# A change to a kernel

A Trainium2 kernel in Tile. Each change is traced through the code before it is run; then its result is given, and at the end why.

## The inputs

From the reference program:

~~~python
D_MODEL = 2048
BATCH = 1
SEQ = 256
DEPTH = 2
CHUNK = 64
Q_BLOCK = 128
HEAD_DIM = 128
EPS = 1e-6
A_HEADS = 6
A_DIM = A_HEADS * HEAD_DIM
B_HEADS = 6
B_Q_LORA = 512
B_KV_LORA = 256
B_NOPE = 128
B_ROPE = 64
B_V = 128
B_DIM = B_HEADS * B_V
ROPE_THETA = 10000.0
C_HEADS = 4
C_QK = 64
C_V = 2 * C_QK
C_DIM = C_HEADS * C_V
REL_BUCKETS = 32
REL_MAX_DIST = 128
D_MIX = A_DIM + B_DIM + C_DIM
IN_SIZES = (A_DIM, A_DIM, A_DIM, A_HEADS, A_DIM,
            B_Q_LORA, B_KV_LORA, B_ROPE, B_DIM,
            2 * C_HEADS * C_QK, 2 * C_HEADS * C_QK, C_DIM, C_DIM)
IN_OFFSETS = tuple(int(v) for v in np.cumsum(IN_SIZES)[:-1])
N_IN = int(sum(IN_SIZES))
DEPTH_2 = 1
HEAD_DIM_2 = 64
D_MIX_2 = D_MODEL
N_HEADS_A = (D_MIX_2 // 2) // HEAD_DIM_2
N_KV_A = N_HEADS_A // 4
WINDOW = 128
N_PREV_A = WINDOW // CHUNK
N_HEADS_B = (D_MIX_2 // 2) // HEAD_DIM_2
N_PREV_B = 8
REL_CLIP = 128
N_REL = 2 * REL_CLIP + 1
DA_Q = N_HEADS_A * HEAD_DIM_2
DA_KV = N_KV_A * HEAD_DIM_2
def setup_inputs(seed=0):
    out = dict(first_inputs(seed))
    for name, value in second_inputs(seed + 1).items():
        if name != "x":
            out[name + "_2"] = value
    return out
def setup_inputs(seed=0):
    import zlib
    import numpy as np
    out = dict(_drawn_inputs(seed))
    spreads = {}
    factors = {'norm_g': 3.295,
     'mla_q_norm_g': 8.0,
     'mla_kv_norm_g': 8.0,
     'lambda_q1': 4.225,
     'lambda_q2': 3.047,
     'lambda_k2': 3.991,
     'diff_subln_g': 7.998,
     'g_mix_2': 7.823,
     'sinks_a_2': 4.769,
     'rel_bias_b_2': 2.917,
     'g_out_a_2': 7.029,
     'g_out_b_2': 8.0,
     'g_ffn_2': 5.356,
     'b_router_group_2': 8.0,
     'b_router_expert_2': 6.731,
     'g_final_2': 8.435,
     'b_ada_final_2': 2.886}
    for name, (base, spread) in spreads.items():
        noise = np.random.default_rng([zlib.crc32(name.encode()), seed]).standard_normal(out[name].shape)
        drawn = base * np.exp(spread * noise) if base else spread * noise
        out[name] = __import__('jax').numpy.asarray(drawn.astype(out[name].dtype))
    for name, factor in factors.items():
        out[name] = (out[name] * factor).astype(out[name].dtype)
    return out
~~~

## The kernel

This version passes the check below. Parts that the changes do not touch are left out, as marked.

~~~python
import math
from contextlib import ExitStack, nullcontext
import numpy as np
import concourse.bass as bass
import concourse.tile as tile
from concourse import mybir
from concourse.bass import ds
F32 = mybir.dt.float32
F32R = mybir.dt.float32r
BF16 = mybir.dt.bfloat16
I32 = mybir.dt.int32
AF = mybir.ActivationFunctionType
# ... lines 13 to 16 left out
P = 128
D = 2048
KT = 16
S = 256
# ... lines 21 to 25 left out
CAP = 32
NQ = P // CAP
CONST_COLS = {}
def _t5_bucket(rel):
    n = np.abs(rel)
    nf = np.maximum(n, 1).astype(np.float32)
    large = 8 + (np.log(nf / np.float32(8)) / np.float32(math.log(16.0)) * np.float32(8)).astype(np.int32)
    large = np.minimum(large, 15)
    return (rel > 0).astype(np.int32) * 16 + np.where(n < 8, n, large)
def make_consts():
# ... lines 36 to 55 left out
    parts["iota"] = np.tile(1.0 + np.arange(CAP, dtype=np.float32)[None, :], (P, 1))
# ... lines 57 to 69 left out
             "absm", "iota", "down32", "stri"]
    parts = {n: parts[n] for n in order}
    off = 0
    cols = {}
    for n, v in parts.items():
        cols[n] = (off, v.shape[1])
        off += v.shape[1]
    return np.ascontiguousarray(np.concatenate(list(parts.values()), 1)), cols
CONST, COLS = make_consts()
def tile_kernel(tc, a, out, dbg=None):
    nc = tc.nc
    es = ExitStack()
    V = nc.vector
    A = nc.scalar
    G = nc.gpsimd
    T = nc.tensor
    cp = es.enter_context(tc.tile_pool(name="cp", bufs=1))
    big = es.enter_context(tc.tile_pool(name="big", bufs=1))
    wk = es.enter_context(tc.tile_pool(name="wk", bufs=2))
    sm = es.enter_context(tc.tile_pool(name="sm", bufs=4))
    pa = es.enter_context(tc.tile_pool(name="pa", bufs=2, space=PSUM))
    pss = es.enter_context(tc.tile_pool(name="pss", bufs=2, space=PSUM))
    pt = es.enter_context(tc.tile_pool(name="pt", bufs=2, space=PSUM))
    dr = es.enter_context(tc.tile_pool(name="dr", bufs=1, space=DRAM))
    def dump(name, ap):
        if dbg is not None and name in dbg:
            nc.sync.dma_start(dbg[name], ap)
    def rawt(shape, name):
        return big.tile(shape, F32, tag="raw", bufs=8, name=name)
    def pslot(shape, dt, name):
        return big.tile(shape, dt, tag="p", bufs=7, name=name)
    def small(n, name):
        return sm.tile([P, n], F32, tag=f"s{n}", name=name)
    cnt = [0]
    def uid(s):
        cnt[0] += 1
        return f"{s}{cnt[0]}"
    def wload(w, k0, nk, n0, n, name):
        t = rawt([P, nk, n], name)
        nc.sync.dma_start(t, w[k0 * P : (k0 + nk) * P, n0 : n0 + n].rearrange("(k p) n -> p k n", p=P))
        return t
    def consts(names, extra=0):
        n = sum(COLS[nm][1] for nm in names)
        t = big.tile([P, n + extra], F32, tag="kk", bufs=1, name=uid("kk"))
        c0 = COLS[names[0]][0]
        nc.sync.dma_start(t[:, 0:n], a["const"][:, c0 : c0 + n])
        r, o = [], 0
        for nm in names:
            w = COLS[nm][1]
            r.append(t[:, o : o + w])
            o += w
        return r + ([t[:, o:]] if extra else [])
    x = big.tile([P, 2, D], F32, name="xres")
    xin = a["x"][0].rearrange("(b p) d -> p b d", p=P)
    def load_x(s):
        nc.sync.dma_start(x[:, :, 512 * s : 512 * s + 512], xin[:, :, 512 * s : 512 * s + 512])
    load_x(0)
# ... lines 127 to 137 left out
    def pcols(group, name, queue):
        rows = wk.tile([P, P], F32, tag="stage", bufs=3, name="rows_" + name)
        n_all = 0
        for nm in group:
            src = a[nm]
            flat = src if len(src.shape) == 1 else src.rearrange("l d -> (l d)")
            n = flat.shape[0] // P
# ... lines 145 to 148 left out
        ps = pt.tile([P, 512], F32, tag="tp", name="ps_" + name)
# ... lines 150 to 178 left out
        ps = pt.tile([P, 512], F32, tag="tp", name=f"ps_{name}")
# ... lines 180 to 186 left out
    def bands(t, h0, queue, name):
        bias = pslot([P, 4, 384], F32, name)
        for dst, c0, n in ((bias[:, :, 128:384], 0, 256), (bias[:, :, 0:128], 128, 128)):
            for i in range(4):
                queue.dma_start(dst[:, i], bass.AP(tensor=t.tensor, offset=t[h0 + i, 0, 127 + c0].offset,
                                                   ap=[[368, 8], [383, 16], [1, n]]))
        for c0 in (64, 320):
            G.memset(bias[0:64, :, c0 : c0 + 64], NEG)
# ... lines 195 to 208 left out
        ps = pt.tile([P, 512], F32, tag="tp", name="rbT")
# ... lines 210 to 218 left out
    def wsplit(view, name, n):
        t = big.tile([P, 2, 2, 512], F32R, tag="hl", bufs=3, name=name)
        split(t[:, 0, :, :n], t[:, 1, :, :n], view)
        return t
    PASS = ((0, 0), (0, 1), (1, 0))
    def tb_ops(n, bank=0):
        return [("T", P * i, P, bank + i // 2, 256 * (i % 2)) for i in range(n)]
    def nb_ops(c, m):
        return [("N", c, m, tb, 0, tb) for tb in range(2)]
    def mm(acc, started, w, xk, ops, last):
        for op in ops:
            kind, c, m, b, o = op[:5]
            for j, (u, v) in enumerate(PASS):
                st = b not in started
                started.add(b)
                if kind == "T":
                    T.matmul(acc[:m, b, o : o + 256], w[:, u, c : c + m], xk[v], start=st, stop=last and j == 2,
                             skip_group_check=True)
                else:
                    tb = op[5]
                    T.matmul(acc[:, b, o : o + m], xk[v][:, P * tb : P * tb + P], w[:, u, c : c + m], start=st,
                             stop=last and j == 2, skip_group_check=True)
    def accum(name=None):
        return pa.tile([P, 2, 512], F32, tag="acc", name=name or uid("acc"))
    def proj(w, n0, n, xT, ops, qs=(0, 1, 2, 3), acc=None, started=None, final=True, k0=0, splitter=None, pre=None, mid=None, by_op=False):
        acc = accum() if acc is None else acc
        started = set() if started is None else started
        for q in qs:
            raws = [wload(w, k0 + 4 * q + 2 * hf, 2, n0, n, uid("raw")) for hf in range(2)]
            if pre:
                pre(q)
            end = final and q == qs[-1]
            hls = []
            for hf in range(2):
                hl = (splitter or wsplit)(raws[hf], uid("hl"), n)
                hls.append(hl)
                if end and by_op:
                    continue
                for kk in range(2):
                    mm(acc, started, hl[:, :, kk, :], [xT[q][:, v, 2 * hf + kk, :] for v in range(2)], ops,
                       end and hf == 1 and kk == 1)
                if mid and hf == 0:
                    mid(q)
                tick()
            if end and by_op:
                for op in ops:
                    for k in range(4):
                        mm(acc, started, hls[k // 2][:, :, k % 2, :], [xT[q][:, v, k, :] for v in range(2)], [op], k == 3)
        return acc
    def rpow(dst, src):
        G.tensor_tensor(dst, src, mhalf.to_broadcast([P, src.shape[-1]]), op=OP.pow)
    def rstd_of_sum(ss, n):
        t = small(2, uid("var"))
        V.tensor_scalar(t, ss, 1.0 / n, EPS, op0=OP.mult, op1=OP.add)
        r = sm.tile([P, 2], F32, tag="rstd", name=uid("rstd"))
        rpow(r, t)
        return r
# ... lines 276 to 283 left out
        ps = pt.tile([P, 512], F32, tag="tp", name=uid("bc"))
        for tb in range(2):
# ... lines 286 to 291 left out
    def xTtile(name):
        return big.tile([P, 2, 4, S], F32R, tag="xm", bufs=7, name=name)
# ... lines 294 to 300 left out
        for tb in range(2):
# ... lines 302 to 323 left out
    def evac_T(dst, ps, rbc, nb, p=P):
        V.tensor_mul(dst, ps, rbc[:p].unsqueeze(1).to_broadcast([p, nb, S]))
    def scores(terms):
        ps = pss.tile([P, 512], F32, tag="s", name=uid("s"))
# ... lines 328 to 333 left out
    def scores_pair(pair):
        pss_ = [pss.tile([P, 512], F32, tag="s", name=uid("s")) for _ in pair]
        for b, c0, n in ((0, 0, 128), (1, 128, 256)):
            for i in range(len(pair[0])):
                for ps, terms in zip(pss_, pair):
                    q_, k_ = terms[i]
                    T.matmul(ps[:, c0 : c0 + n], q_(b), k_[:, 0:n], start=b + i == 0, stop=i == len(terms) - 1,
# ... lines 341 to 345 left out
    def softmax(t, scale, sink=None):
        mn = small(2, uid("mn"))
        for b, c0, c1 in QB:
            V.tensor_reduce(mn[:, b : b + 1], t[:, c0:c1], axis=AX.X, op=OP.min)
        se = small(2, uid("se"))
        for b, c0, c1 in QB:
            A.activation(t[:, c0:c1], t[:, c0:c1], AF.Exp, bias=mn[:, b : b + 1], scale=-1.0,
# ... lines 353 to 356 left out
    def normalize(t, r):
        for b, c0, c1 in QB:
            A.activation(t[:, c0:c1], t[:, c0:c1], AF.Copy, scale=r[:, b : b + 1])
    def transpose_P(t):
        ps = pt.tile([P, 512], F32, tag="tp", name=uid("pT"))
        for i in range(3):
            T.transpose(ps[:, P * i : P * i + P], t[:, P * i : P * i + P], ident)
        pT = wk.tile([P, 384], F32, tag="pT", bufs=2, name=uid("pTs"))
        A.copy(pT, ps[:, :384])
        return pT
    def pv_T(pT, v0, v1):
        o = pt.tile([P, 512], F32, tag="tp", name=uid("o"))
        T.matmul(o[:, :S], v0, pT[:, 0:256], start=True, stop=False, skip_group_check=True)
        T.matmul(o[:, P:S], v1, pT[:, 256:384], start=False, stop=True, skip_group_check=True)
        return o
    def mtile(name):
        return big.tile([P, 2, 4, S], F32R, tag="xm", bufs=7, name=name)
    def mod_row(v, c0, n, dst):
        nc.gpsimd.dma_start(dst, modd[v : v + 1, c0 : c0 + n].to_broadcast([P, n]))
# ... lines 376 to 378 left out
    def next_strip(q):
        if q < 3:
            xT.append(transpose_strip(q + 1, "norm_g", 0))
# ... lines 382 to 397 left out
    cact = cp.tile([P, KT], F32, name="cact")
    ada_on = [False]
    def ada_start():
        cc = cols("c_2", KT)
        cth = wk.tile([P, KT], F32, tag="m", bufs=3, name="cth")
        A.activation(cth, cc, AF.Tanh, scale=0.5)
        V.scalar_tensor_tensor(cth, cth, 1.0, cc, op0=OP.add, op1=OP.mult)
        V.tensor_scalar_mul(cact, cth, 0.5)
        ada_on[0] = True
    modd = dr.tile([8, D], F32, name="modd")
    modc = {}
    def mod_cols(v0):
        rows = wk.tile([32, P], F32, tag="stage", bufs=3, name=uid("mrow"))
        nc.gpsimd.dma_start(rows, modd[v0 : v0 + 2, :].rearrange("v (k p) -> (v k) p", p=P))
        ps = pt.tile([P, 512], F32, tag="tp", name=uid("mcol"))
        T.transpose(ps[:, :32], rows, ident[:32, :32])
        t = cp.tile([P, 32], F32, name=f"modc{v0}")
        V.tensor_copy(t, ps[:, :32])
        modc[v0], modc[v0 + 1] = t[:, 0:KT], t[:, KT : 2 * KT]
    def quads(t, k):
        return t[..., 512 * (k // 4) : 512 * (k // 4) + 512].rearrange("p (c j) -> p j c", j=4)[:, k % 4, :]
    def mod_quads(v0, gname):
        rows = wk.tile([12, 512], F32, tag="stage", bufs=3, name=uid("mquad"))
        nc.gpsimd.dma_start(rows[0:8, :], modd[v0 : v0 + 2, :].rearrange("v (m c) -> (v m) c", m=4))
        nc.gpsimd.dma_start(rows[8:12, :], a[gname][0].rearrange("(m c) -> m c", m=4))
        ps = pt.tile([P, 512], F32, tag="tp", name=uid("mqc"))
        for j in range(4):
            T.transpose(ps[:, 12 * j : 12 * j + 12], quads(rows, j), ident[:12, :12])
        t = cp.tile([P, 48], F32, name=f"modc{v0}")
        V.tensor_copy(t.rearrange("p (v m j) -> p j v m", v=3, m=4), ps[:, :48].rearrange("p (j v m) -> p j v m", j=4, v=3))
        modc[v0], modc[v0 + 1] = t[:, 0:KT], t[:, KT : 2 * KT]
        return t[:, 2 * KT : 3 * KT]
    def ada_gen():
        for v in (1, 0, 2, 4, 3, 5, 7, 6):
            w, n0 = (a["w_ada_2"][0], D * v) if v < 6 else (a["w_ada_final_2"], D * (v - 6))
            acc = wk.tile([P, D], F32, tag="ada", bufs=1, name=uid("ada"))
            for k in range(KT):
                ck = cact[:, k : k + 1]
                for h in range(2):
                    raw = rawt([P, 1024], uid("raw"))
                    nc.sync.dma_start(raw, w[P * k : P * k + P, n0 + 1024 * h : n0 + 1024 * h + 1024])
                    ah = acc[:, 1024 * h : 1024 * h + 1024]
                    if k == 0:
                        V.tensor_scalar_mul(ah, raw, ck)
                    else:
                        V.scalar_tensor_tensor(ah, raw, ck, ah, op0=OP.mult, op1=OP.add)
                    if k + h < KT:
                        yield
            ps = pt.tile([P, 512], F32, tag="tp", name=uid("adap"))
            for s in range(4):
                T.matmul(ps[32 * s : 32 * s + 32, :], ones[:, 0:32], acc[:, 512 * s : 512 * s + 512], start=True, stop=True,
                         skip_group_check=True)
            row = wk.tile([P, 512], F32, tag="stage", bufs=3, name=uid("arow"))
            A.copy(row, ps)
            for s in range(4):
                nc.gpsimd.dma_start(modd[v : v + 1, 512 * s : 512 * s + 512], row[32 * s : 32 * s + 1, :], accum_op=OP.add)
            ada_done.add(v)
            yield
    ada_done = set()
    ada_it = ada_gen()
    ada_acc = [0.0]
    RATE = 0.590
    HEAD = 0.500
    PAIR = 1.000
    def tick(rate=RATE):
        if not ada_on[0]:
            return
        ada_acc[0] += rate
        while ada_acc[0] >= 1.0:
            ada_acc[0] -= 1.0
            next(ada_it, None)
    def ada_finish(v=None):
        while v is None or v not in ada_done:
            try:
                next(ada_it)
            except StopIteration:
                return
    def layer(l, xT, ssq):
        w_in = a["w_in"][l]
        mT = [mtile(uid("mT")) for _ in range(4)]
# ... lines 478 to 481 left out
        def latent(w0, nb, extra, **kw):
# ... lines 483 to 485 left out
            def spl(view, name, n):
                hl = wsplit(view, name, n)
                for v in range(2):
                    A.copy(hl[:, v, :, n : n + 64], hl[:, v, :, n - 64 : n].bitcast(F32))
                return hl
# ... lines 491 to 514 left out
        rstd = rstd_of(ssq, D)
# ... lines 516 to 543 left out
        def uq():
            qn = pslot([P, 6, S], F32, uid("qn"))
            for u in range(3):
                acc = accum()
                started = set()
                for hf in range(2):
                    hl = big.tile([P, 2, 2, 512], F32R, tag="hl", bufs=3, name=uid("hl"))
                    raw = wload(a["w_uq"][l], 2 * hf, 2, 384 * u, 384, uid("raw"))
                    v4 = raw.rearrange("p k (h c) -> p k h c", h=2)
                    for c0, c1, o in ((0, 128, 0), (128, 192, 256)):
                        w_ = c1 - c0
                        for kk in range(2):
                            dh = hl[:, 0, kk, o : o + 2 * w_].rearrange("p (h c) -> p h c", h=2)
                            dl = hl[:, 1, kk, o : o + 2 * w_].rearrange("p (h c) -> p h c", h=2)
                            split(dh, dl, v4[:, kk, :, c0:c1])
                    for kk in range(2):
                        mm(acc, started, hl[:, :, kk, :], [c_[:, 2 * hf + kk, :] for c_ in cqT], tb_ops(3),
                           hf == 1 and kk == 1)
# ... lines 562 to 566 left out
        def ukv():
            kn = pslot([P, 6, S], F32, uid("kn"))
            vb = pslot([P, 2, 768], F32, uid("vb"))
            for u in range(3):
                raw = wload(a["w_ukv"][l], 0, 2, 512 * u, 512, uid("raw"))
                hl = wsplit(raw, uid("hl"), 512)
# ... lines 573 to 575 left out
                for kk in range(2):
                    xk = [c_[:, kk, :] for c_ in ckvT]
                    mm(acc, started, hl[:, :, kk, :], xk, ops, kk == 1)
                    wv = hl[:, :, kk, :].rearrange("p u (h c) -> p u h c", h=2)[:, :, :, 128:256]
# ... lines 580 to 588 left out
        def gateT(w0, mid=None):
            g = pslot([P, 6, S], F32, uid("gate"))
            for n0, nb, o in ((0, 4, 0), (512, 2, 4)):
                if n0 and mid:
                    mid()
                acc = proj(w_in, w0 + n0, nb * P, xT, tb_ops(nb))
# ... lines 595 to 611 left out
        for h in range(6):
# ... lines 613 to 620 left out
            pT = transpose_P(t)
            o = pv_T(pT, vb[:, 0, P * h : P * h + P], vb[:, 1, P * h : P * h + P])
# ... lines 623 to 627 left out
        for tb in range(2):
# ... lines 629 to 632 left out
        for tb in range(2):
# ... lines 634 to 656 left out
        for h in range(6):
# ... lines 658 to 662 left out
            pT = transpose_P(t)
            o = pv_T(pT, va[:, 0, P * h : P * h + P], va[:, 1, P * h : P * h + P])
# ... lines 665 to 673 left out
        for g in range(2):
# ... lines 675 to 678 left out
            qk.append(t)
# ... lines 680 to 682 left out
        for tb in range(2):
# ... lines 684 to 691 left out
        for tb in range(2):
# ... lines 693 to 701 left out
        for h in range(4):
            ts_, rs = [], []
            halves = [slice(64 * i, 64 * i + 64) for i in range(2)]
            for ps in scores_pair([[(qsl(cqh[z, h, :]), ckh[z, h, :])] for z in halves]):
                t = wk.tile([P, 384], F32, tag="t", bufs=3, name=uid("t"))
                V.scalar_tensor_tensor(t, ps[:, :384], -sc, bias[:, h, :], op0=OP.mult, op1=OP.add)
                rs.append(softmax(t, 1.0))
                ts_.append(t)
# ... lines 710 to 713 left out
            for b, c0, c1 in QB:
                V.scalar_tensor_tensor(t1[:, c0:c1], t1[:, c0:c1], r1[:, b : b + 1], t2[:, c0:c1], op0=OP.mult, op1=OP.add)
            pT = transpose_P(t1)
            o = pt.tile([P, 512], F32, tag="tp", name=uid("oc"))
            vh = [vc[:, b, P * h : P * h + P] for b in range(2)]
            T.matmul(o[:, 0:P], pT[:, 0:128], vh[0], start=True, stop=True, skip_group_check=True)
            T.matmul(o[:, P:S], pT[:, 128:256], vh[0], start=False, stop=False, skip_group_check=True)
            T.matmul(o[:, P:S], pT[:, 256:384], vh[1], start=False, stop=True, skip_group_check=True)
# ... lines 722 to 742 left out
        def fin(s):
# ... lines 744 to 754 left out
            if l == 0:
                nxT.append(transpose_strip(s, "norm_g", 16))
# ... lines 757 to 772 left out
    V.scalar_tensor_tensor(A1, A1, 1.0, cols("g_mix_2", KT), op0=OP.add, op1=OP.mult)
    with tc.high_priority():
        vs = []
        for ss in (ssq, ssq1):
            t = small(2, uid("rr_s"))
            V.tensor_reduce(t, ss, axis=AX.X, op=OP.add)
            vs.append(t)
        V.tensor_scalar(vs[0], vs[0], 1.0 / D, EPS, op0=OP.mult, op1=OP.add)
        t = small(2, "rr_t")
        V.tensor_scalar_mul(t, vs[0], EPS)
        chain = V.scalar_tensor_tensor(t, vs[1], 1.0 / D, t, op0=OP.mult, op1=OP.add)
# ... lines 784 to 789 left out
    for q in range(4):
# ... lines 791 to 805 left out
        hT.append(t)
    for tb in range(2):
# ... lines 808 to 810 left out
    def qsplit(view, name, n):
        t = big.tile([P, 2, 2, 512], F32R, tag="hl", bufs=3, name=name)
        for hf in range(2):
            src = view[:, :, 256 * hf : 256 * hf + 256].rearrange("p k (r c) -> p k r c", c=64)
            dh, dl = [t[:, v].rearrange("p k (r a c) -> p k r a c", a=2, c=64)[:, :, :, hf, :] for v in range(2)]
            split(dh, dl, src)
        return t
    absm, iota, down, rest = consts(["absm", "iota", "down32"], KT * 36 + 324)
    wr = rest[:, 0 : KT * 36].rearrange("p (k n) -> p k n", k=KT)
# ... lines 820 to 838 left out
        ps = pt.tile([P, 512], F32, tag="tp", name=uid("os"))
        for tb in range(2):
# ... lines 841 to 856 left out
    def b_pair(jp, mts, qb, kb, vb, sq, bias):
        pTs = []
        halves = [slice(64 * i, 64 * i + 64) for i in range(2)]
        for i, ps in enumerate(scores_pair([[(qsl(qb[z, jp % 4, :]), kb[z, jp % 4, :])] for z in halves])):
# ... lines 861 to 864 left out
            pTs.append(transpose_P(t))
# ... lines 866 to 869 left out
    def a_pair(jp, mts, qa, ka, va, sq):
# ... lines 871 to 873 left out
        for i in range(2):
# ... lines 875 to 880 left out
            for b, c0, c1 in QB:
                V.tensor_reduce(mn[:, b : b + 1], t[:, c0:c1], axis=AX.X, op=OP.min)
            V.tensor_scalar(mn, mn, sc, nsink[:, h : h + 1], op0=OP.mult, op1=OP.min)
            se = small(2, uid("se"))
            for b, c0, c1 in QB:
                A.activation(t[:, c0:c1], t[:, c0:c1], AF.Exp, bias=mn[:, b : b + 1], scale=-sc,
# ... lines 887 to 893 left out
            pTs.append(transpose_P(t))
# ... lines 895 to 897 left out
    def projT(n0, name, splitter=None):
        t = pslot([P, 4, S], F32, uid(name))
        acc = proj(w_in, n0, 512, hT, tb_ops(4), splitter=splitter)
# ... lines 901 to 905 left out
    for u in range(2):
        mT2b.append(mtile(uid("oT")))
# ... lines 908 to 919 left out
    for gp in range(2):
        mT2.append(mtile(uid("oT")))
# ... lines 922 to 936 left out
    mod_row(2, 0, 1536, gtA)
    mod_row(2, 1536, 512, gtB[:, 0, :])
    ada_finish(3)
    gffn = mod_quads(3, "g_ffn_2")
    m2 = modc[3]
    G2 = modc[4]
    V.scalar_tensor_tensor(G2, G2, 1.0, gffn, op0=OP.add, op1=OP.mult)
    for c0, c1, nm in ((0, 4, "w_router_group_2"), (4, 36, "w_router_expert_2")):
        src = a[nm][0].rearrange("(m p j) n -> p m j n", p=P, j=4)
        for m_ in range(4):
            nc.sync.dma_start(wr[:, 4 * m_ : 4 * m_ + 4, c0:c1], src[:, m_])
    nc.sync.dma_start(br[:, 0:4], a["b_router_group_2"].to_broadcast([P, 4]))
    nc.sync.dma_start(br[:, 4:36], a["b_router_expert_2"].to_broadcast([P, 32]))
    psb = pt.tile([P, 512], F32, tag="tp", name="psb")
    for k in range(KT):
        T.matmul(psb[:, 0:36], m2[:, k : k + 1].to_broadcast([P, P]), wr[:, k, :], start=k == 0, stop=k == KT - 1)
    V.tensor_add(br, br, psb[:, 0:36])
    ssq2 = sm.tile([P, 2, 4], F32, tag="ssq", name="ssq2")
    psl = pss.tile([P, 512], F32, tag="s", name="psl")
    def add_half(s, acc, r):
        for tb in range(2):
            xs = x[:, tb, 512 * s : 512 * s + 512]
            u = wk.tile([P, 512], F32, tag="stage", bufs=3, name=uid("u"))
            V.scalar_tensor_tensor(u, acc[:, tb, :], r[:, tb : tb + 1], gt1(s), op0=OP.mult, op1=OP.mult)
            V.tensor_add(xs, xs, u)
    for s in range(4):
        add_half(s, proj(a["w_out_2"][0], 512 * s, 512, mT2b, nb_ops(0, 512), qs=(0, 1), k0=8), rb_)
    wtags = ["xm"] * 5 + ["hl", "ada", "hl", "hl"]
    wbufs = {"raw": 8, "hl": 3, "xm": 7, "ada": 1}
    wn = [0]
    def etile(shape, tag=None):
        if tag is None:
            tag = wtags[wn[0] % len(wtags)]
            wn[0] += 1
        return (wk if tag == "ada" else big).tile(shape, F32, tag=tag, bufs=wbufs[tag], name=uid("ew"))
    def eload(src, shape, tag=None):
        t = etile(shape, tag)
        nc.sync.dma_start(t, src)
        return t
    GU = [(v, 4 * q, 4, False) for q in range(4) for v in range(2)]
    GU0 = [(0, 0, 4, False), (1, 0, 4, False), (0, 4, 4, False), (0, 8, 3, True), (0, 11, 3, True), (0, 14, 2, True),
           (1, 4, 4, False), (1, 8, 4, False), (1, 12, 4, False)]
    def gu_rows(w, m):
        return w[512 * m : 512 * m + 512, :].rearrange("(p j) n -> p j n", j=4)
    def load_gu(e, chunks):
        r = {}
        for v, k0, nk, pre in chunks:
            w = a[("w_gate_2", "w_up_2")[v]][0, e]
            t = pslot([P, nk, 512], F32, uid("ewp")) if pre else etile([P, nk, 512], "xm" if e == 1 and k0 == 0 else None)
            k = k0
            while k < k0 + nk:
                n = min(4 - k % 4, k0 + nk - k)
                nc.sync.dma_start(t[:, k - k0 : k - k0 + n, :], gu_rows(w, k // 4)[:, k % 4 : k % 4 + n, :])
                k += n
            for k in range(nk):
                r[v, k0 + k] = t[:, k, :]
        return r
    def load_d(e):
        r = {}
        for f in range(4):
            for h in range(2):
                t = eload(a["w_down_2"][0, e, P * f : P * f + P, 1024 * h : 1024 * h + 1024], [P, 1024], "raw")
                for s in range(2):
                    r[f, 2 * h + s] = t[:, 512 * s : 512 * s + 512]
        return r
    def load_d_strip(e, c0, n, f, nf):
        return eload(a["w_down_2"][0, e, P * f : P * (f + nf), c0 : c0 + n].rearrange("(f p) n -> p f n", p=P), [P, nf, n], "raw")
    gu0 = load_gu(0, GU0[:6])
    for s in range(4):
        add_half(s, proj(a["w_out_2"][0], 512 * s, 512, mT2, nb_ops(0, 512), qs=(0, 1), by_op=s == 3), ra)
        square_strip(ssq2, s)
        for j2 in range(2):
            ps = pt.tile([P, 2, S], F32, tag="tp", name=uid("x2t"))
            for j in range(2):
                k = 4 * s + 2 * j2 + j
                for tb in range(2):
                    T.transpose(ps[:, j, P * tb : P * tb + P], quads(x[:, tb, :], k), ident)
            for j in range(2):
                k = 4 * s + 2 * j2 + j
                h = wk.tile([P, S], F32, tag="m", bufs=3, name=uid("xg"))
                if j == 0:
                    A.activation(h, ps[:, j, :], AF.Copy, scale=G2[:, k : k + 1])
                else:
                    V.tensor_scalar_mul(h, ps[:, j, :], G2[:, k : k + 1])
                for tb in range(2):
                    T.matmul(psl[:, 64 * tb : 64 * tb + 36], h[:, P * tb : P * tb + P], wr[:, k, :], start=k + tb == 0,
                             stop=k == KT - 1, skip_group_check=True)
    dump("x2", x)
    ada_finish()
    rstd2 = rstd_of(ssq2, D)
    rscr = wk.tile([P, 512], F32, tag="stage", bufs=3, name="rscr")
    roff = [0]
    def rtile(n, name):
        o = roff[0]
        roff[0] += 2 * n
        return rscr[:, o : o + 2 * n].rearrange("p (b n) -> p b n", b=2)
    L = rtile(36, "L")
    for tb in range(2):
# ... lines 1035 to 1037 left out
    def first_max(v, shape, name):
        n = shape[-1]
        outer = math.prod(shape[1:-1])
        def view(t, last):
            return t if len(shape) == 3 else t.rearrange("p b (g e) -> p b g e", e=last)
        def wide(t):
            return view(t, 1).to_broadcast(shape)
# ... lines 1045 to 1049 left out
        if len(shape) == 4:
            dn = dn.unsqueeze(1)
        V.tensor_mul(eq, eq, dn.to_broadcast(shape))
# ... lines 1053 to 1098 left out
    slot = rest[:, 772:836].rearrange("p (b n) -> p b n", b=2)
# ... lines 1100 to 1103 left out
    V.tensor_add(both, both, psr[:, 96:128])
    V.tensor_reduce(cnt_f, both, axis=AX.X, op=OP.max)
    gt2A = pslot([P, 1536], F32, "gt2A")
    mod_row(5, 0, 1536, gt2A)
    mod_row(5, 1536, 512, gtB[:, 1, :])
    def gt2(s):
        return gt2A[:, 512 * s : 512 * s + 512] if s < 3 else gtB[:, 1, :]
    xe_m = [pslot([P, 12, P], F32, uid("xe")) for _ in range(2)]
    xe_t = pslot([P, 3, 4, P], F32, "xet")
    y_m = [pslot([P, 3, 512], F32, uid("y")) for _ in range(2)]
    def xe(i, k):
        return xe_m[i][:, k, :] if k < 12 else xe_t[:, i, k - 12, :]
    def yv(i, s):
        return y_m[i][:, s, :] if s < 3 else gtB[:, 2 * i, :]
    def gather(slots, weights, i, n):
        oh = wk.tile([P, 2, n * CAP], F32, tag="rbc", bufs=3, name=uid("oh"))
        ow = wk.tile([P, 2, n * CAP], F32, tag="m", bufs=3, name=uid("ow"))
        for tb in range(2):
            o3 = oh[:, tb, :].rearrange("p (e c) -> p e c", e=n)
            V.tensor_tensor(o3, slots[:, tb, :].unsqueeze(2).to_broadcast([P, n, CAP]),
                            iota.unsqueeze(1).to_broadcast([P, n, CAP]), op=OP.is_equal)
        m = n * CAP
        ps = pt.tile([P, 512], F32, tag="tp", name=uid("rs"))
        for tb in range(2):
            T.matmul(ps[:, :m], rstd2[:, tb : tb + 1].to_broadcast([P, P]), oh[:, tb, :],
# ... lines 1129 to 1135 stand in the diff
                V.tensor_tensor(ow[:, tb, :].rearrange("p (e c) -> p e c", e=n), o3,
                                weights[:, tb, :].unsqueeze(2).to_broadcast([P, n, CAP]), op=OP.mult)
            ps = pt.tile([P, 512], F32, tag="tp", name=uid("owT"))
            for tb in range(2):
                T.transpose(ps[:m, P * tb : P * tb + P], ow[:, tb, :], ident)
            A.copy(C, ps[:m, 0:256])
        def quarter(k4):
            if k4 == 3:
                weights_T()
            ps = pt.tile([P, 512], F32, tag="tp", name=uid("xg"))
            for j in range(4):
                k = 4 * k4 + j
                for tb in range(2):
                    T.matmul(ps[:, m * j : m * j + m], quads(x[:, tb, :], k), oh[:, tb, :], start=j + tb == 0,
                             stop=tb == 1, skip_group_check=True)
            for j in range(4):
                k = 4 * k4 + j
                dst = xe(i, k)[:, :m]
                V.scalar_tensor_tensor(dst, ps[:, m * j : m * j + m], G2[:, k : k + 1], rs, op0=OP.mult, op1=OP.mult)
                A.activation(dst, dst, AF.Identity, bias=m2[:, k : k + 1])
        return C, quarter
    def expert_gu(i, b, gu, quarter=None, nxt=None):
        ps = pss.tile([P, 512], F32, tag="s", name=uid("gu"))
        if quarter:
            quarter(0)
        for k in range(0, KT, 2):
            if quarter and k % 4 == 0 and k < 12:
                quarter(k // 4 + 1)
            for v in range(2):
                for d in range(2):
                    c = CAP * (2 * v + d)
                    T.matmul(ps[c : c + CAP, :], xe(i, k + d)[:, CAP * b : CAP * b + CAP], gu(v, k + d),
                             start=k == 0, stop=k == KT - 2, skip_group_check=True)
            if nxt and k % 4 == 2:
                nxt(k // 4)
        g = wk.tile([P, 512], F32, tag="stage", bufs=3, name=uid("gus"))
        A.copy(g, ps)
        ps = pt.tile([P, 512], F32, tag="tp", name=uid("guT"))
        for f in range(4):
            T.matmul(ps[:, 2 * CAP * f : 2 * CAP * f + 2 * CAP], g[:, P * f : P * f + P], fold, start=f == 0, stop=True,
                     skip_group_check=True)
        v4 = ps[:, : 8 * CAP].rearrange("p (f c) -> p f c", f=4)
        th = wk.tile([P, 4, CAP], F32, tag="m", bufs=3, name=uid("eth"))
        A.activation(th, v4[:, :, 0:CAP], AF.Tanh, scale=0.5)
        V.scalar_tensor_tensor(th, th, 1.0, v4[:, :, 0:CAP], op0=OP.add, op1=OP.mult)
        aT = wk.tile([P, 4, CAP], F32, tag="m", bufs=3, name=uid("aT"))
        V.scalar_tensor_tensor(aT, th, 0.5, v4[:, :, CAP : 2 * CAP], op0=OP.mult, op1=OP.mult)
        return aT
    def down(acc, aT, wd, i, b):
        for f in range(4):
            for s in range(4):
                T.matmul(acc[CAP * s : CAP * s + CAP, 0, :], aT[:, f, :], wd(f, s), start=f == 0, stop=f == 3,
                         skip_group_check=True)
        for s in range(4):
            h = slice(CAP * s, CAP * s + CAP)
            V.tensor_mul(yv(i, s)[CAP * b : CAP * b + CAP, :], acc[h, 0, :], gt2(s)[h, :])
    def combine(C, i, n, s, dst, first=False):
        for tb in range(2):
            ps = pss.tile([P, 512], F32, tag="s", name=uid("cb"))
            T.matmul(ps, C[:n, P * tb : P * tb + P], yv(i, s)[:n, :], start=True, stop=True)
            d = dst(tb)[:, 512 * s : 512 * s + 512]
            if first:
                A.copy(d, ps)
            else:
                V.tensor_add(d, d, ps)
    gu0.update(load_gu(0, GU0[6:]))
    d0 = load_d(0)
    def rows(c, t):
# ... lines 1204 to 1208 left out
            T.matmul(ps, ones, d.rearrange("p a b -> p (a b)"), start=True, stop=True)
            A.copy(t[:, 512 * s : 512 * s + 512], ps)
    fold = cp.tile([P, 2 * CAP], F32, name="fold")
    idq = ident.rearrange("p (v d c) -> p v d c", v=2, d=2)
    V.tensor_add(fold.rearrange("p (v c) -> p v c", v=2), idq[:, :, 0, :], idq[:, :, 1, :])
    def overflow(y):
        cnt_i = cp.tile([P, 1], I32, name="cnt_i")
        V.tensor_copy(cnt_i, cnt_f)
        rv = nc.values_load(cnt_i[0:1, 0:1], min_val=0, max_val=S)
        with tc.If(rv > CAP):
            sd = dr.tile([2, 2, P, NE], F32, name="slotd")
            for j, t_ in ((0, slot), (1, comb)):
                nc.gpsimd.dma_start(sd[j].rearrange("b p e -> p b e"), t_)
            with tc.For_i(0, NE, 1) as e:
                so = sm.tile([P, 2, 2], F32, tag="so", bufs=2, name="so")
                nc.gpsimd.dma_start(so, sd[:, :, :, ds(e, 1)].rearrange("j b p o -> p j (b o)"))
                for rnd in range(1, S // CAP):
                    V.tensor_scalar_add(so[:, 0, :], so[:, 0, :], -float(CAP))
                    C, quarter = gather(so[:, 0, :].unsqueeze(2), so[:, 1, :].unsqueeze(2), 0, 1)
                    def gu(v, k):
                        t = wk.tile([P, 512], F32, tag="stage", bufs=3, name=uid("ow"))
                        m = k // 4
                        nc.gpsimd.dma_start(t, a[("w_gate_2", "w_up_2")[v]][0, ds(e, 1), 512 * m : 512 * m + 512, :]
                                            .rearrange("o (p j) n -> p j (o n)", j=4)[:, k % 4, :])
                        return t
                    aT = expert_gu(0, 0, gu, quarter)
                    def wd(f, s):
                        t = wk.tile([P, 512], F32, tag="stage", bufs=3, name=uid("ow"))
                        nc.gpsimd.dma_start(t, a["w_down_2"][0, ds(e, 1), P * f : P * f + P, 512 * s : 512 * s + 512]
# ... lines 1238 to 1245 stand in the diff
    C, quarter = quad(0)
    for q in range(LAST + 1):
        i = q % 2
        for b in range(NQ):
            e = NQ * q + b
            gw = gu0 if e == 0 else gu1 if e == 1 else load_gu(e, GU) if e > 2 else {**gu2, **load_gu(2, GU[2:])}
            if e == 0:
                gu1 = load_gu(1, GU)
                gu2 = load_gu(2, GU[:2])
            nxt = None
            if b == NQ - 1 and q < LAST:
                C_next, nxt = quad(q + 1)
            aT = expert_gu(i, b, lambda v, k: gw[v, k], None if e else quarter, nxt)
            if e == NE - 6:
                mod_cols(6)
                V.scalar_tensor_tensor(modc[7], modc[7], 1.0, cols("g_final_2", KT), op0=OP.add, op1=OP.mult)
            if e == NE - 3:
                for tb in range(2):
                    V.tensor_add(x[:, tb, :], x[:, tb, :], y[tb])
                gf, hf = [big.tile([P, D], F32, tag="xm", bufs=7, name=n) for n in ("gf", "hf")]
                rows(modc[7], gf)
                rows(modc[6], hf)
            if e < NE - 1:
                wd = load_d(e) if e else d0
                down(accum(), aT, lambda f, s: wd[f, s], i, b)
        if q == 0:
            y = [big.tile([P, D], F32, tag="xm", bufs=7, name=f"y{tb}") for tb in range(2)]
        if q < LAST:
            for s in range(4):
                combine(C, i, P, s, lambda tb: y[tb], q == 0)
            C = C_next
        if q == 2:
            overflow(y)
    STRIPS = ((0, 1024), (1024, 512), (1536, 512))
    ssq3 = sm.tile([P, 2, 4], F32, tag="ssq3", bufs=1, name="ssq3")
    for c0, n in STRIPS:
        m = n // 4
        nf = 1024 // n
        wd = [load_d_strip(NE - 1, c0, n, f, nf) for f in range(0, 4, nf)]
        ps = pa.tile([P, 2, 512], F32, tag="acc", name=uid("dn"))[:, 0, :m]
        for f in range(4):
            for v in range(4):
                T.matmul(ps[CAP * v : CAP * v + CAP, :], aT[:, f, :], wd[f // nf][:, f % nf, m * v : m * v + m], start=f == 0,
                         stop=f == 3, skip_group_check=True)
        for v in range(4):
            s, o = (c0 + m * v) // 512, (c0 + m * v) % 512
            h = slice(CAP * v, CAP * v + CAP)
            V.tensor_mul(yv(i, s)[P - CAP : P, o : o + m], ps[h, :], gt2(s)[h, o : o + m])
        for s in range(c0 // 512, (c0 + n) // 512):
            xs = [x[:, tb, 512 * s : 512 * s + 512] for tb in range(2)]
            for tb in range(2):
                ps = pss.tile([P, 512], F32, tag="s", name=uid("cb"))
                T.matmul(ps, C[:, P * tb : P * tb + P], yv(i, s), start=True, stop=True)
                V.tensor_add(xs[tb], xs[tb], ps)
                square(xs[tb], ssq3[:, tb, s : s + 1], A)
            if s == 3:
                with tc.high_priority():
                    rstd3 = rstd_of(ssq3, D)
            for tb in range(2):
                V.tensor_mul(xs[tb], xs[tb], gf[:, 512 * s : 512 * s + 512])
    ov = out[0].rearrange("(b p) d -> p b d", p=P)
    for s in range(4):
        c = slice(512 * s, 512 * s + 512)
        for tb in range(2):
            xs = x[:, tb, c]
            V.scalar_tensor_tensor(xs, xs, rstd3[:, tb : tb + 1], hf[:, c], op0=OP.mult, op1=OP.add)
            if s == 0:
                nc.sync.dma_start(ov[:, tb, c], xs)
        if s:
            nc.sync.dma_start(ov[:, :, c], x[:, :, c])
    es.close()
INS = ['x', 'norm_g', 'w_in', 'b_forget', 'mla_q_norm_g', 'w_uq', 'mla_kv_norm_g', 'w_ukv', 'lambda_q1', 'lambda_k1',
       'lambda_q2', 'lambda_k2', 'diff_subln_g', 'rel_bias', 'w_out', 'final_norm_g', 'c_2', 'w_ada_2', 'b_ada_2',
       'g_mix_2', 'w_in_2', 'sinks_a_2', 'rel_bias_b_2', 'g_out_a_2', 'g_out_b_2', 'w_out_2', 'g_ffn_2',
       'w_router_group_2', 'b_router_group_2', 'w_router_expert_2', 'b_router_expert_2', 'w_gate_2', 'w_up_2',
       'w_down_2', 'w_ada_final_2', 'b_ada_final_2', 'g_final_2']
def kernel(**inputs):
    import concourse.bacc as bacc
    from concourse.bass_utils import run_bass_kernel_spmd
    nc = bacc.Bacc("TRN2", target_bir_lowering=False, num_devices=1)
    arrays, aps = {}, {}
    for name in INS:
        v = np.ascontiguousarray(inputs[name])
        arrays[f"in_{name}_dram"] = v
        aps[name] = nc.dram_tensor(f"in_{name}_dram", v.shape, mybir.dt.from_np(v.dtype), kind="ExternalInput").ap()
    arrays["const_dram"] = CONST
    aps["const"] = nc.dram_tensor("const_dram", CONST.shape, F32, kind="ExternalInput").ap()
    out = nc.dram_tensor("out_0_dram", (1, S, D), F32, kind="ExternalOutput").ap()
    with tile.TileContext(nc) as tc:
        tile_kernel(tc, aps, out)
    r = run_bass_kernel_spmd(nc, [arrays], core_ids=[0])
    return r.results[0]["out_0_dram"]
~~~

## The check

Each version is built for the chip and then run in the instruction-level simulator with its race detector on. The run must end, and the outputs must be finite and agree with the reference within bounds. A version can fail by a data race, a semaphore race, a deadlock, NaN or inf, wrong values, a read of memory that it has not written, or a refusal by the build. The simulator fills memory that was never written with NaN and refuses most reads of bytes that still belong to an earlier tile. Tile gives a tile its slot at its first write; tiles of one tag take their slots in the order in which the code first writes them, while other ready work may be reordered; a deadlock over slots is found when the kernel is built.

## Change 1, to the kernel above

~~~diff
--- before.py
+++ after.py
@@ -1129,7 +1129,7 @@
                      start=tb == 0, stop=tb == 1, skip_group_check=True)
         rs = wk.tile([P, m], F32, tag="pT", bufs=2, name=uid("rsb"))
         A.copy(rs, ps[:, :m])
-        C = wk.tile([m, S], F32, tag="t" if n > 1 else "pT", bufs=3 if n > 1 else 2, name=uid("C"))
+        C = wk.tile([m, S], F32, tag="t", bufs=3, name=uid("C"))
         def weights_T():
             for tb in range(2):
                 o3 = oh[:, tb, :].rearrange("p (e c) -> p e c", e=n)
@@ -1238,8 +1238,6 @@
                                           .rearrange("o p n -> p (o n)"))
                         return t
                     down(accum(), aT, wd, 0, 0)
-                    for s in range(4):
-                        combine(C, 0, CAP, s, lambda tb: y[tb])
     def quad(q):
         return gather(slot[:, :, NQ * q : NQ * q + NQ], comb[:, :, NQ * q : NQ * q + NQ], q % 2, NQ)
     LAST = NE // NQ - 1
~~~

### Trace

1. Hunk 1 alters `gather`: `C`, shape [m, S] F32, now always uses pool `wk`, tag "t", bufs=3. For n > 1 nothing changes. For n == 1 (only in `overflow`) it leaves tag "pT", bufs=2. Hunk 2 removes the four `combine(C, 0, CAP, s, ...)` calls after `down(accum(), aT, wd, 0, 0)`. They used `C`, `yv(0, s)`, `pss` tag "s" and `y[tb]`.

2. Size of the moved tile. With n = 1, m = 32, so `C` is [32, 256] F32, 1024 bytes per partition. Tag "t" already holds [P, 384] F32 tiles, 1536 bytes. A slot takes the maximum of its tag, so nothing grows. The "pT" slot still serves `pT` of [P, 384], so it does not shrink. No space fault.

3. Can tag "t" run out of slots? In the expert phase its users are the C tiles. For q = 0 the first `C` is written in `weights_T` from `quarter(3)`. In `expert_gu` for e = 3, `nxt(k // 4)` runs at k = 2, 6, 10, 14, so `nxt(3)` writes the next C.
 - Middle trip, q = 2: C of quad 3 is written during e = 11. Then `combine(C, i, P, s, ...)` reads C of quad 2 for s = 0..3, `C = C_next` follows, and `overflow(y)` is traced.
 - Entering the `If`, only C of quad 3 must stay live: one of three slots, two free.

4. Inside the loop. For rnd = 1 a C is written by `A.copy(C, ps[:m, 0:256])` and nothing reads it. Its last accessor is that copy, so its release needs only the copy. Rnd 2 takes another slot, and so on to rnd 7. None waits on anything after the loop. "pT" now carries only `rs` there, read by the four quarters and then done. Demand falls, so no slot cycle appears.

5. Does the loop overwrite C of quad 3? It is read later by the q = 3 combines, so it is not released before the `If`, and a loop tile cannot take its slot. C of quad 4 is first written at e = 15 and can use a freed slot. For the final quad 7 the live C is used in the STRIPS loop. Those counts match the passing layout.

6. Waits that go with the removed block. `down` writes `yv(0, s)[0:32]` and nothing reads it in the loop; the next round overwrites it through VectorE. Quad 4 (i = 0) later rewrites all 128 partitions, b = 0..3, before its combine. Quad 3 uses i = 1, namely `y_m[1]`, `xe_m[1]`, `xe_t[:, 1]` and `gtB[:, 2, :]`. No read of stale rows follows. `gtB[:, 0, :]` for i = 0 is rewritten the same way. Ordering between these accesses is generated by the framework.

7. PSUM. `ps` from `pss` tag "s" is no longer taken by combine in the loop; `expert_gu` still takes one per round and reads it with `A.copy(g, ps)`. `accum()` is released after the four `V.tensor_mul` reads. No bank loses a guard.

8. Values. Is the removed sum needed? `combine` was the only place where the overflow experts' output reached `y`. If the branch is entered, tokens with slot number above 32 in an expert lose that contribution, and `y` is wrong. The branch is `tc.If(rv > CAP)`, where rv comes from `V.tensor_reduce(cnt_f, both, axis=AX.X, op=OP.max)`, the largest expert load.

9. Is the branch taken? The main path keeps slots 1..32 per expert: `iota` runs 1..CAP. With 256 tokens and the 32 experts of the router, an even load is 8 per selected expert per token: 16 for two choices. The number of choices is in omitted lines, and so is the draw of the inputs. The factors 8.0 and 6.731 on the router biases could skew the load, so more than 32 in one expert cannot be excluded. The branch, if taken, runs 32 experts times 7 rounds, each round loading every weight tile again (32 + 16 DMAs), about 10,750 DMAs. That is the form of a rare fallback. The printed lines do not settle it.

10. If the branch is not taken, hunk 2 has no effect on numbers, and `y`, `C` and `yv` of the main path are untouched. The code inside is still built: `C` written and unread, `y` an unused parameter, both legal.

11. Weighing. No race, space or slot fault follows. The only real fault is conditional on an expert load above 32, which would give finite wrong values. The riskiest new access is the loop's C in tag "t", closed by `bufs=3` with only C of quad 3 live across the loop. The forecast is a pass, with the data-dependent branch as the remaining risk.

Verdict before the run: it passes the check (chance of passing: 73 in 100).

### Result

The version deadlocked.

~~~text
DeadlockException: Deadlock detected!
Tile C2521_15884 (needed by I-15856, BassTileConditionalBlock from kernel.py::1218) is waiting for a slot of tag 't' of pool 'wk' (bufs=3); only 1 of that tag's slots is held (by C2489_15659), but this control-flow block can't start until as many are free as its body uses.
Tile ew2988_17703 (needed by I-17704, InstDMACopy from kernel.py::989) is waiting for a slot of tag 'xm' of pool 'big' (bufs=7); all of that tag's slots are held by ew2965_17603, ew2966_17605, ew2967_17607, ew2972_17617, ew2987_17701, y0_14814, y1_14815.
Tile ew2991_17709 (needed by I-17710, InstDMACopy from kernel.py::989) is waiting for a slot of tag 'hl' of pool 'big' (bufs=3); all of that tag's slots are held by ew2968_17609, ew2970_17613, ew2971_17615.
Tile ew2992_17711 (needed by I-17712, InstDMACopy from kernel.py::989) is waiting for a slot of tag 'ada' of pool 'wk' (bufs=1); all of that tag's slots are held by ew2969_17611.
Tile ew3000_17762 (needed by I-17763, InstDMACopy from kernel.py::974) is waiting for a slot of tag 'raw' of pool 'big' (bufs=8); all of that tag's slots are held by ew2978_17664, ew2979_17666, ew2980_17668, ew2981_17670, ew2982_17672, ew2983_17674, ew2984_17676, ew2985_17678.
If the tiles on a line above must be live at the same time, raise bufs= for their tag or give some of them another tag.
  line 1332, in kernel: with tile.TileContext(nc) as tc:
~~~

## Why change 1 failed

Another version passed the same check. Against the failing version (the hunks that bear on the fault; 8 others are left out):

~~~diff
--- before.py
+++ after.py
@@ -1129,7 +1141,7 @@
                      start=tb == 0, stop=tb == 1, skip_group_check=True)
         rs = wk.tile([P, m], F32, tag="pT", bufs=2, name=uid("rsb"))
         A.copy(rs, ps[:, :m])
-        C = wk.tile([m, S], F32, tag="t", bufs=3, name=uid("C"))
+        C = wk.tile([m, S], F32, tag="t" if n > 1 else "pT", bufs=3 if n > 1 else 2, name=uid("C"))
         def weights_T():
             for tb in range(2):
                 o3 = oh[:, tb, :].rearrange("p (e c) -> p e c", e=n)
@@ -1234,10 +1246,12 @@
                     aT = expert_gu(0, 0, gu, quarter)
                     def wd(f, s):
                         t = wk.tile([P, 512], F32, tag="stage", bufs=3, name=uid("ow"))
-                        nc.gpsimd.dma_start(t, a["w_down_2"][0, ds(e, 1), P * f : P * f + P, 512 * s : 512 * s + 512]
-                                          .rearrange("o p n -> p (o n)"))
+                        nc.gpsimd.dma_start(t, a["w_down_2"][0, ds(e, 1), :, 512 * s : 512 * s + 512]
+                                            .rearrange("o (p j) n -> p j (o n)", j=4)[:, f, :])
                         return t
                     down(accum(), aT, wd, 0, 0)
+                    for s in range(4):
+                        combine(C, 0, CAP, s, lambda tb: y[tb])
     def quad(q):
         return gather(slot[:, :, NQ * q : NQ * q + NQ], comb[:, :, NQ * q : NQ * q + NQ], q % 2, NQ)
     LAST = NE // NQ - 1
~~~

The failure comes from the edit that put the overflow path's `C` on tag "t". `for rnd in range(1, S // CAP)` traces seven gathers, hence seven `C` tiles, inside `tc.If(rv > CAP)`. The rule comes from the message: the block "can't start until as many are free as its body uses". One slot is held and two are free, so the body must be charged all three; the message does not print that number.

The holder, C2489_15659, fits quad 3's `C`. It is written during e = 11 by `C_next, nxt = quad(q + 1)`, before `if q == 2: overflow(y)`, and is read by the q = 3 combines traced after the block. Those combines need expert results whose "s", "tp" and "acc" tiles are first written after the block's tiles of the same tags. The block therefore waits for C2489, and C2489's readers wait behind the block. The "xm", "hl", "ada" and "raw" lines are likely weight prefetches stalled behind it.

In the repair, `tag="t" if n > 1 else "pT"` removes the fault. In the body `rs` and `C` then share the two "pT" slots. Quad 3's own `rs` was last read in its quarters at e = 11, so no "pT" tile needs to live across the block. That cures the cycle.

On a chip. The build stops while the instructions are being ordered, so no program exists and nothing reaches a chip.

The trace in hindsight. Step 4 went wrong. Step 3 correctly counted "one of three slots, two free". Step 4 then let rounds take slots one at a time, "Rnd 2 takes another slot", and concluded that "no slot cycle appears". It assumed without checking that slots are handed out inside the block as if it were straight-line code, so short lifetimes would suffice. The printed `with tc.If(rv > CAP)` is scheduled as one unit, and seven `C` tiles over `bufs=3` charge all three slots at entry. Step 5 even stated that quad 3's `C` "is not released before the `If`", which is the other half of the cycle, but used it only to rule out an overwrite. Step 11 repeated the error by offering `bufs=3` as the closing line. The original conditional tag was the visible clue.

Step 8's second fault, the lost `combine(C, 0, CAP, s, lambda tb: y[tb])`, is genuine if the branch is entered. It is not run here, and the passing version restores those calls.

To carry over. When a tile inside a `tc.If` body moves to another tag, compare the slots its body uses, with a repeated allocation able to claim every buffer, against those left free by tiles written before the block and read after it. Short lifetimes inside the body do not lower that entry demand.
